# A change to a kernel

A Trainium2 kernel in raw Bass. Each change is traced through the code before it is run; then its result is given, and at the end why.

## The inputs

From the reference program:

~~~python
D_MODEL = 1024
BATCH = 1
SEQ = 512
DEPTH = 1
CTX_LEN = 256
GRID_W = 64
EPS = 1e-6
CHUNK = 128
A_GROUPS = 8
A_WIDTH = 1024
A_GROUP_DIM = A_WIDTH // A_GROUPS
N_HEADS = 16
N_KV_HEADS = 4
HEAD_DIM = 64
B_WIDTH = N_HEADS * HEAD_DIM
KV_WIDTH = N_KV_HEADS * HEAD_DIM
WINDOW = 128
BLOCK = 128
ROPE_BASE = 10000.0
N_EXPERTS = 16
CAPACITY_FACTOR = 2
D_EXPERT = 2048
OFF_U = 0
OFF_VA = OFF_U + A_WIDTH
OFF_Q = OFF_VA + A_WIDTH
OFF_K = OFF_Q + B_WIDTH
OFF_VB = OFF_K + KV_WIDTH
OFF_GATE = OFF_VB + KV_WIDTH
IN_COLS = OFF_GATE + 2 * D_MODEL
N_META = 16
N_DIR = 2
RWKV_HEADS = 8
RWKV_WIDTH = RWKV_HEADS * HEAD_DIM
DECAY_LORA = 64
ICL_LORA = 64
GATE_LORA = 160
LNX_EPS = 64e-5
ATTN_Q_HEADS = 8
ATTN_KV_HEADS = 2
ATTN_GROUP = ATTN_Q_HEADS // ATTN_KV_HEADS
ATTN_Q_WIDTH = ATTN_Q_HEADS * HEAD_DIM
ATTN_KV_WIDTH = ATTN_KV_HEADS * HEAD_DIM
Q_BLOCK = 128
ROPE_THETA = 10000.0
AXIS_DIM = HEAD_DIM // 2
AXIS_FREQS = AXIS_DIM // 2
D_FF = 4 * D_MODEL
NORM_EPS = 1e-6
def setup_inputs(seed=0):
    out = dict(first_inputs(seed))
    for name, value in second_inputs(seed + 1).items():
        if name != "x":
            out[name + "_2"] = value
    for name, value in third_inputs(seed + 2).items():
        if name != "x":
            out[name + "_3"] = value
    return out
def setup_inputs(seed=0):
    import zlib
    import numpy as np
    out = dict(_drawn_inputs(seed))
    spreads = {}
    factors = {'norm1_g': 2.829,
     'b_merge_gate': 8.0,
     'gmlp_ln_g': 4.497,
     'gmlp_ln_b': 8.0,
     'b_spatial': 8.0,
     'attn_sink': 64.0,
     'norm2_g': 3.139,
     'k_norm_g_2': 2.892,
     'pre_norm_3': 8.0,
     'post_norm_3': 8.0,
     'even_conv_b_3': 64.0,
     'ret_gn_3': 200.0,
     'q_a_norm_3': 8.0,
     'kv_a_norm_3': 8.0}
    for name, (base, spread) in spreads.items():
        noise = np.random.default_rng([zlib.crc32(name.encode()), seed]).standard_normal(out[name].shape)
        drawn = base * np.exp(spread * noise) if base else spread * noise
        out[name] = __import__('jax').numpy.asarray(drawn.astype(out[name].dtype))
    for name, factor in factors.items():
        out[name] = (out[name] * factor).astype(out[name].dtype)
    return out
~~~

## The kernel

This version passes the check below. Parts that the changes do not touch are left out, as marked.

~~~python
from contextlib import ExitStack, contextmanager
import numpy as np
import concourse.bass as bass
from concourse import mybir
ALU = mybir.AluOpType
ACT = mybir.ActivationFunctionType
AX = mybir.AxisListType
F32 = mybir.dt.float32
I32 = mybir.dt.int32
P = 128
D = 1024
KC = D // P
SEQ = 512
CTX = 256
META = 16
# ... lines 16 to 19 left out
EXPERTS, CAP, DFF = 16, 64, 2048
EXPERT_TILES = 12
# ... lines 22 to 25 left out
def common_constants():
    p = np.arange(P)
    ident = np.eye(P)
    ones = np.ones((P, P))
    head = (p[:, None] // 64 == p[None] // 64)
    rot16, rot32 = np.zeros((P, P)), np.zeros((P, P))
    for half, m in ((16, rot16), (32, rot32)):
# ... lines 33 to 51 left out
def first_constants():
    a = np.arange(P)
    neg = np.float32(-1e30)
    before = np.where(a[None] >= a[:, None], 0, neg)
    after = np.where(a[None] <= a[:, None], 0, neg)
    return [*grid_tables(), ("window", np.concatenate([before, np.zeros((P, P)), after, np.zeros((P, CTX))], 1)),
            ("late", np.concatenate([before, np.zeros((P, P + CTX))], 1)), ("iota", np.tile(np.arange(1, CAP + 1), (P, 1)))]
def second_constants():
    p, f = np.arange(P)[:, None] % LB, np.arange(LB)[None]
    before = [p < f, p > f]
# ... lines 62 to 82 left out
    return np.ascontiguousarray(np.concatenate([np.asarray(a, np.float32) for _, a in parts], 1))
def columns(parts):
    at, where = 0, {}
# ... lines 86 to 96 left out
    def __init__(self, sem):
        self.sem, self.base, self.sent = sem, 0, 0
    def add(self, by):
        self.sent += by
        return by
    def at(self, n):
        return self.base + n
# ... lines 104 to 107 left out
    def __init__(self, engine, count):
        self.engine, self.count = engine, count
# ... lines 110 to 112 left out
class Core:
    def __init__(self, nc, ctx, dram):
# ... lines 115 to 120 left out
        self.common = sb("common", [P, columns(common_constants())[1]])
        self.area = sb("area", [P, 2560])
        self.param = sb("param", [P, 232])
        self.mod = sb("mod", [P, 48, 2])
        self.gains = sb("gains", [P, 24])
        self.rstd = sb("rstd", [P, TOK2])
        self.small = sb("small", [P, 64])
        self.work = sb("work", [P, 2300])
        self.psum = ctx.enter_context(nc.psum_tensor("banks", [P, BANKS * 512], F32))
        self.bank = [self.psum[:, 512 * i:512 * i + 512] for i in range(BANKS)]
# ... lines 131 to 146 left out
        self.side = [{k: count(f"side{i}_{k}") for k in ("squared", "summed", "kept", "rooted", "inverse", "spread", "chunk", "shifted", "step")}
                     for i in range(6)]
        self.ada = {k: count(f"ada_{k}") for k in ("cleared", "silu", "rows", "turned")}
        self.mix = {k: count(f"mix_{k}") for k in ("row_sums", "row_sums_kept", "centred", "squared", "squares_added", "rooted", "scaled", "mixed", "mixed_read", "step")}
        self.ret = {k: count(f"retention_{k}") for k in ("keys_turned", "scored", "keys_read", "scores_read", "kv_full", "values_full", "state", "taken")}
# ... lines 152 to 157 stand in the diff
                           "values", "scan_full", "states", "taken", "step"))
        self.tile = [list(named(("pe_to_act", "pe_to_dve", "act_read", "dve_read", "dve_step", "pool_scaled", "pool_masked"), 16 + 7 * i).values())
                     for i in range(3)]
        self.seven = named(("product", "copied", "out11", "out12", "out21", "out22", "u2", "u3", "first", "second", "third", "fourth", "sums", "plain",
# ... lines 162 to 166 left out
        self.tiles, self.named, self.issued, self.done = [], {}, 0, 0
# ... lines 168 to 171 left out
    def c(self, area, name, rows=slice(0, P)):
        where, tensor = self.maps[area]
        a, b = where[name]
        return tensor[rows, a:b]
    def col(self, name, i, rows=slice(0, P)):
        at = self.pcols[name] + i
        return self.param[rows, at:at + 1]
    def use_params(self, which, at=0):
# ... lines 180 to 184 left out
    def plan(self, name, w, c0, c1, k0=0, k1=None, wide=SLOT_COLS):
# ... lines 186 to 210 left out
        self.slot, self.turn, self.before, last, turns = [], [], [], {}, [0] * slots
# ... lines 212 to 233 left out
    def ring_tile(self, n):
        return self.ring[self.slot[n]]
    def weight_ready(self, engine, n):
        landed = self.weight_in[self.slot[n]]
        engine.wait_ge(landed.sem, landed.at(16 * (self.turn[n] + 1)))
# ... lines 239 to 246 left out
class DenseStage:
    def __init__(self, core, jobs, banks=range(BANKS), before=(), lanes=(), loads=(), pool_too=False):
        self.pool_too, self.later = pool_too, 0
        self.core, self.banks, self.before, self.lanes, self.loads = core, list(banks), before, lanes, loads
        self.ready = {}
        self.emptied = {"act": core.read_act, "dve": core.read_dve}
        self.work, self.units, self.first = [], [], {}
        count, full, nb = {"act": 0, "dve": 0}, 0, len(self.banks)
        for name, groups_for in jobs:
            self.first[name] = len(self.units)
            for c0, cw, group in core.named[name]:
                todo = list(groups_for(c0, cw))
                gs = []
                for i, (m, nn, operands, by, evict, *post) in enumerate(todo):
# ... lines 261 to 263 left out
                    unit = dict(m=m, nn=nn, operands=operands, by=by, evict=evict, post=post[0] if post else None, nth=count[by],
                                used=group[-1][0] + 1 if last else None, full=full, bank=core.bank[self.banks[at % nb]],
# ... lines 266 to 273 left out
    def after(self, name, i, other, j, by=1):
# ... lines 275 to 277 left out
        sem = self.emptied[unit["by"]]
        engine.wait_ge(sem.sem, sem.at(unit["nth"]))
    def tensor(self, pe):
        core = self.core
        at = 0
# ... lines 283 to 306 left out
        core = self.core
# ... lines 308 to 315 left out
                                engine.wait_ge(core.weight_used.sem, u["used"])
# ... lines 317 to 337 left out
        core = self.core
# ... lines 339 to 372 left out
        core.nc.tensor.matmul(bank, core.c("common", "ident"), core.common[:, 0:512], start=True, stop=True)
# ... lines 374 to 394 left out
def units_of(x, tokens, read, by="act", post=None, first=0):
    def groups_for(c0, cw):
        for c in range(0, cw, P):
            m = min(P, cw - c)
            for t0, t1 in splits_of(tokens):
                ch = first + (c0 + c) // P
                yield (m, t1 - t0, lambda w, k, kk, c=c, m=m, t0=t0, t1=t1: (w[:, k, c:c + m], x(kk)[:, t0:t1]), by,
                       lambda eng, ps, ch=ch, t0=t0, t1=t1: read(eng, ps, ch, t0, t1),
# ... lines 403 to 409 left out
    def __init__(self, core, sems, x, kc, tokens, squares, out, gain, n, eps=1e-6, shift=None, square=None, post=None, banks=(0, 2, 6),
                 keep=None, root_at=32):
        self.parted, self.sums_ahead = False, False
        self.core, self.s, self.x, self.kc, self.tokens, self.squares, self.out = core, core.side[sems], x, kc, tokens, squares, out
        self.gain, self.n, self.eps, self.shift, self.square, self.post = gain, n, eps, shift, square, post
        self.wide = min(4, kc) if kc != 3 else 2
        self.early_root = tokens > CTX and kc == KC and square != "act"
        bank = lambda i: core.psum[:, 512 * i:]
        self.part, self.sums, self.spread = bank(banks[0])[:, 0:tokens], bank(banks[1]), bank(banks[2])[:, 0:tokens]
        self.keep = core.rstd[:, 0:tokens] if keep is None else keep
        self.root = core.small[:, root_at:root_at + 5]
    def ready(self, pe, k):
        sem = self.s["shifted" if self.shift else "chunk"]
# ... lines 423 to 433 left out
        core, s, mm, tokens = self.core, self.s, self.core.nc.tensor.matmul, self.tokens
        g, rows = self.wide, slice(0, 32 * self.wide)
        for k0, k1 in ((0, 4), (4, 6), (6, 8)) if self.sums_ahead else [(k0, min(k0 + g, self.kc)) for k0 in range(0, self.kc, g)]:
# ... lines 437 to 445 left out
        last.then_inc(s["summed"].sem, s["summed"].add(1))
        yield
        pe.wait_ge(s["kept"].sem, s["kept"].at(1))
        for i, (t0, m) in enumerate(token_tiles(tokens)):
            last = mm(self.sums[0:m, i:i + 1], self.keep[rows, t0:t0 + m], core.c("common", "first32")[rows], start=True, stop=True)
        last.then_inc(s["summed"].sem, s["summed"].add(1))
        yield
    def pe_spread(self, pe):
        core, s, mm, tokens = self.core, self.s, self.core.nc.tensor.matmul, self.tokens
# ... lines 455 to 459 left out
        last.then_inc(s["spread"].sem, s["spread"].add(1))
        yield
    def act_sums(self, act):
        core, s, nc, tokens = self.core, self.s, self.core.nc, self.tokens
# ... lines 464 to 468 left out
                nc.scalar.activation(self.squares[:, k, 0:tokens], self.x[:, k, 0:tokens], ACT.Square).then_inc(s["squared"].sem, s["squared"].add(1))
# ... lines 470 to 472 left out
        act.wait_ge(s["summed"].sem, s["summed"].at(1))
        nc.scalar.copy(self.keep[rows], self.part[rows]).then_inc(s["kept"].sem, s["kept"].add(1))
        yield
        act.wait_ge(s["summed"].sem, s["summed"].at(2))
        full, tail = tokens // P, tokens % P
        ins = root(core, self.root[:, 0:full], self.sums[:, 0:full], self.n, self.eps)
        if tail:
            ins = root(core, self.root[0:tail, full:full + 1], self.sums[0:tail, full:full + 1], self.n, self.eps)
        ins.then_inc(s["rooted"].sem, s["rooted"].add(1))
# ... lines 482 to 488 left out
                                     bias=self.shift(k)).then_inc(s["shifted"].sem, s["shifted"].add(1))
# ... lines 490 to 493 left out
        pe.wait_ge(self.s["squared"].sem, self.s["squared"].at(k + 1))
    def dve_sums(self, dve):
        core, s, nc, tokens = self.core, self.s, self.core.nc, self.tokens
# ... lines 497 to 502 left out
                nc.vector.tensor_tensor(self.squares[:, k, 0:tokens], of, of, ALU.mult).then_inc(s["squared"].sem, s["squared"].add(1))
        yield
        dve.wait_ge(s["rooted"].sem, s["rooted"].at(1))
        full, tail = tokens // P, tokens % P
        ins = nc.vector.reciprocal(self.root[:, 0:full], self.root[:, 0:full])
# ... lines 508 to 514 left out
        dve.wait_ge(s["spread"].sem, s["spread"].at(1))
# ... lines 516 to 523 left out
    def __init__(self, norm):
        self.pe, self.act, self.dve = norm.pe_sums, norm.act_sums, norm.dve_sums
class Modulate(Side):
    def __init__(self, norm, gain, shift):
        self.norm, self.gain, self.shift = norm, gain, shift
# ... lines 529 to 531 left out
    def dve(self, dve):
        norm = self.norm
        for k in range(norm.kc):
            at = norm.out[:, k, 0:norm.tokens]
            norm.core.nc.vector.tensor_scalar(at, at, self.gain(k), self.shift(k), ALU.mult, ALU.add).then_inc(norm.s["shifted"].sem, norm.s["shifted"].add(1))
        yield
    def ready(self, pe, k):
        pe.wait_ge(self.norm.s["shifted"].sem, self.norm.s["shifted"].at(k + 1))
class SquaresLanded(Side):
    def __init__(self, norm, landed, tables):
        self.norm, self.landed, self.tables = norm, landed, tables
    def pe(self, pe):
        yield
    def act(self, act):
        norm = self.norm
        self.landed(act)
        for k in range(norm.kc):
            norm.core.nc.scalar.activation(norm.squares[:, k, 0:norm.tokens], norm.x[:, k, 0:norm.tokens],
                                           ACT.Square).then_inc(norm.s["squared"].sem, norm.s["squared"].add(1))
# ... lines 551 to 557 left out
class NormRest(Side):
    def __init__(self, norm):
# ... lines 560 to 570 stand in the diff
        pe.wait_ge(self.s["chunk"].sem, self.s["chunk"].at(k + 1))
    def pe(self, pe):
# ... lines 573 to 590 stand in the diff
            last.then_inc(s["summed"].sem, s["summed"].add(1))
        yield
        pe.wait_ge(s["inverse"].sem, s["inverse"].at(1))
        if self.meta:
            mm(self.spread_meta, self.r_meta.broadcast_to([META, P]), ident[0:META, 0:META], start=True, stop=True)
        for to, r in ((self.both, self.r12), (self.first, self.r1)):
            for t in range(4):
                last = mm(to[:, t * P:(t + 1) * P], r[:, t:t + 1].broadcast_to([P, P]), ident, start=True, stop=True)
            last.then_inc(s["spread"].sem, s["spread"].add(1))
# ... lines 600 to 634 stand in the diff
        dve.wait_ge(s["spread"].sem, s["spread"].at(1))
        if self.meta:
            nc.vector.tensor_tensor(out, out, self.spread_meta.unsqueeze(1).broadcast_to([P, KC, META]), ALU.mult)
# ... lines 638 to 641 left out
class FirstNorm(Side):
    def __init__(self, norms, gain, x_free=None):
        self.norms, self.gain, self.s, self.x_free = norms, gain, norms.core.side[5], x_free
    def dve(self, dve):
# ... lines 646 to 648 left out
        for k in range(KC):
            dve.wait_ge(s["spread"].sem, s["spread"].at(2))
            ins = n.core.nc.vector.scalar_tensor_tensor(out=n.x[:, k, :], in0=n.x[:, k, :], scalar=self.gain(k), in1=n.first, op0=ALU.mult, op1=ALU.mult)
            if k == KC - 1:
                ins.then_inc(self.s["shifted"].sem, self.s["shifted"].add(1))
            yield
class Beside(Side):
    def __init__(self, side, other):
        self.side, self.other, self.ready = side, other, side.ready
# ... lines 658 to 660 left out
class NormAgain(Side):
    def __init__(self, core, sems, x, root, gain, out):
        self.core, self.s, self.x, self.gain, self.out = core, core.side[sems], x, gain, out
        self.r, self.r_meta = root[:, 4:8], root[0:META, 8:9]
        self.spread = core.psum[:, 7 * 512 - META:8 * 512]
# ... lines 666 to 668 left out
        core, s, mm, ident = self.core, self.s, self.core.nc.tensor.matmul, self.core.c("common", "ident")
# ... lines 670 to 672 left out
        last.then_inc(s["spread"].sem, s["spread"].add(1))
# ... lines 674 to 676 left out
        dve.wait_ge(s["spread"].sem, s["spread"].at(1))
# ... lines 678 to 681 left out
class HeadNorm(Side):
    def __init__(self, core, sems, x, chunks, tokens, squares, keep, sel, pick, per, n, eps, gain, out, banks, root, first=None,
                 after=None, scale=None, floor=None):
        self.after, self.scale, self.floor = after, scale, floor
        self.core, self.s, self.x, self.chunks, self.tokens, self.squares, self.keep = core, core.side[sems], x, chunks, tokens, squares, keep
        self.sel, self.pick, self.per, self.n, self.eps, self.gain, self.out, self.root = sel, pick, per, n, eps, gain, out, root
        self.groups = [range(c, min(c + 4, chunks)) for c in range(0, chunks, 4)]
        bank = lambda i: core.psum[:, 512 * i:]
        self.part, self.sums, self.spread = bank(banks[0])[:, 0:tokens], bank(banks[1]), [bank(b)[:, 0:tokens] for b in banks[2:]]
        self.first = first
        tiles = token_tiles(tokens)
        self.col = lambda t, c: (t * chunks + c) * per
    def pe(self, pe):
        core, s, mm, tokens, per = self.core, self.s, self.core.nc.tensor.matmul, self.tokens, self.per
        for i, cs in enumerate(self.groups):
            if i:
                pe.wait_ge(s["kept"].sem, s["kept"].at(i))
# ... lines 699 to 778 left out
    def __init__(self, core, sems, x, chunks, tokens, sel, n, banks):
        self.core, self.s, self.x, self.chunks, self.tokens, self.sel, self.n = core, core.side[sems], x, chunks, tokens, sel, n
        self.sums = [core.psum[:, 512 * b:512 * b + tokens] for b in banks]
# ... lines 782 to 802 left out
    def __init__(self, core, sems, x, chunks, tokens, rot, cos, sin, banks, tmp, first=None):
        self.core, self.s, self.x, self.chunks, self.tokens = core, core.side[sems], x, chunks, tokens
        self.rot, self.cos, self.sin, self.first, self.running = rot, cos, sin, first, {}
        self.turned = [core.psum[:, 512 * b:512 * b + tokens] for b in banks]
        self.tmp = tmp
# ... lines 808 to 834 left out
    def __init__(self, n):
        self.n = n
# ... lines 837 to 841 left out
    def __init__(self, side, n):
        self.side, self.n = side, n
# ... lines 844 to 850 left out
    def __init__(self, core, sems, x, out, chunks, tokens, banks, first):
        self.core, self.s, self.x, self.out, self.chunks, self.tokens, self.first = core, core.side[sems], x, out, chunks, tokens, first
        self.swapped = [core.psum[:, 512 * b:512 * b + tokens] for b in banks]
# ... lines 854 to 886 left out
def root(core, out, sums, n, eps):
    return core.nc.scalar.activation(out, sums, ACT.Sqrt, scale=1.0 / n, bias=core.eps[eps][0:out.shape[0]])
def root_ahead(core):
    root(core, core.small[:, 58:59], core.zero, 1, 1e-6)
# ... lines 891 to 899 left out
    def __init__(self, tensor, at):
        self.tensor, self.at = tensor, at
# ... lines 902 to 904 left out
def attention(core, pairs, scale, rows, probs, dv, base=0, gate=None, rest=None, beside=None):
# ... lines 906 to 913 left out
    turned, result = core.psum[:, 4 * 512:7 * 512], core.bank[7]
    TAIL, R = 1024, 1280
# ... lines 916 to 1076 left out
    def __init__(self, core, rows, bank, at, evicted, slots):
        self.core, self.rows, self.bank, self.at, self.evicted, self.slots = core, rows, bank, at, evicted, slots
# ... lines 1079 to 1095 left out
    def __init__(self, core, va, u, ws, bsB, mixed, consts, sums, square, banks, banks_free, u_ready, va_ready):
        self.banks_free = banks_free
        self.core, self.va, self.u, self.ws, self.bsB, self.mixed, self.consts, self.sums, self.square = core, va, u, ws, bsB, mixed, consts, sums, square
        self.banks, self.u_ready, self.va_ready = [core.bank[b] for b in banks], u_ready, va_ready
        self.mean, self.var = core.small[:, 24:28], core.small[:, 28:32]
# ... lines 1101 to 1185 left out
    def __init__(self, core, name, silu, kept, i):
        self.core, self.silu, self.kept, self.i = core, silu, kept, i
        self.last_tile = core.named[name][0][2][0][0]
# ... lines 1189 to 1215 left out
    def __init__(self, products, count, ready):
        self.products, self.count, self.inputs_ready = products, count, ready
# ... lines 1218 to 1237 left out
    def __init__(self, *regions):
        self.regions = list(regions)
    def __call__(self, n):
        return self.regions.pop(0)[:, 0:n]
def first_block(core):
# ... lines 1243 to 1292 left out
            def turn(i):
                pe.wait_ge(core.ada["rows"].sem, core.ada["rows"].at(i + 1))
                for c in range(4):
                    j = 4 * i + c
                    mm = nc.tensor.matmul(core.bank[1][:, 2 * j:2 * j + 2], rows_a[:, i, c * P:(c + 1) * P], core.c("common", "pick16")[:, 0:2],
                                          start=True, stop=True)
                return mm
# ... lines 1300 to 1450 left out
    squares = S3[:, :, 0:SEQ]
# ... lines 1452 to 1461 left out
    def added(dve, p):
# ... lines 1463 to 1486 left out
    gain, shift = core.gains[:, 16:24], core.mod[:, 24:32, 0]
# ... lines 1488 to 1500 left out
    def __init__(self, core, wr, gain, shift, gained, row, bank):
        self.core, self.s, self.wr, self.gain, self.shift, self.gained, self.row, self.bank = core, core.side[0], wr, gain, shift, gained, row, bank
# ... lines 1503 to 1517 left out
class Router(Side):
# ... lines 1519 to 1541 left out
    def pe(self, pe):
        core, nc, s, mm = self.core, self.core.nc, self.s, self.core.nc.tensor.matmul
        ones, ident, pick16, first32 = (core.c("common", name) for name in ("ones", "ident", "pick16", "first32"))
# ... lines 1545 to 1607 left out
    def dve(self, dve):
# ... lines 1609 to 1641 left out
        nc.vector.tensor_copy(self.least_wide, self.least.broadcast_to([EXPERTS, P])).then_inc(core.v2p.sem, core.v2p.add(1))
# ... lines 1643 to 1648 left out
        counted, kept = self.counted, self.kept_ties
# ... lines 1650 to 1659 left out
def experts(core, x, xtok, rank, aff, iota, gain, shift):
# ... lines 1661 to 1663 left out
    PAIRS, n0 = EXPERTS // 2, core.expert_tile
    by_tokens = lambda t: t.rearrange("p (t s) -> p t s", t=4)
    onehot, weighted = by_tokens(core.area[:, 1024:1536]), by_tokens(core.area[:, 1536:2048])
    spread = [core.work[:, 512 + 512 * i:1024 + 512 * i] for i in range(2)]
    sg, hid = core.work[:, 1536:2048], core.work[:, 0:512]
    xe = [flat[3][:, D * i:D * i + D].rearrange("p (k s) -> p k s", k=KC) for i in range(2)]
    hT = flat[3][:, 2 * D:3 * D].rearrange("p (f s) -> p f s", s=CAP)
# ... lines 1671 to 1676 stand in the diff
    masks = second_constants()
    core.place("second", masks, core.area)
    ahead_of = [(core.slab[0].rearrange("p (k t) -> p k t", k=KC)[:, :, 0:META], core.dram["meta"]),
# ... lines 1680 to 1684 left out
    squares = core.slab[6].rearrange("p (k t) -> p k t", k=KC)[:, :, 0:SEQ]
    with core.stage() as block:
# ... lines 1687 to 1694 left out
        def _(pe):
            mm = nc.tensor.matmul
            def gather(i, halves=range(2)):
                pe.wait_ge(moe["picked"].sem, moe["picked"].at(2 * i + 1))
                for half in halves:
                    if i >= 1:
                        if half == 0:
                            pe.wait_ge(moe["xe_act"].sem, moe["xe_act"].at(i))
                            pe.wait_ge(moe["spread_read"].sem, moe["spread_read"].at(i))
                        else:
                            pe.wait_ge(moe["xe_dve"].sem, moe["xe_dve"].at(i))
                    for c in range(4):
                        ch = 4 * half + c
# ... lines 1708 to 1711 left out
            def turn_onehot(i):
                pe.wait_ge(moe["picked"].sem, moe["picked"].at(2 * i + 2))
                pe.wait_ge(moe["xe_act"].sem, moe["xe_act"].at(i + 1))
# ... lines 1715 to 1720 stand in the diff
                for ch in range(KC):
                    g = KC * i + ch
                    if g >= 2:
                        pe.wait_ge(moe["added"].sem, moe["added"].at(g - 1))
                    mm(CB[g % 2][:, :], y[:, ch * P:(ch + 1) * P], spread[i % 2], start=True,
                       stop=True).then_inc(moe["comb_full"].sem, moe["comb_full"].add(1))
            def two_halves(n, out, lhsT, first, last):
# ... lines 1728 to 1733 left out
                ins.then_inc(used.sem, 1)
# ... lines 1735 to 1748 left out
            def turn(e, f):
                g = 2 * e + f
                pe.wait_ge(moe["hidden"].sem, moe["hidden"].at(g + 1))
                if g >= 1:
                    pe.wait_ge(moe["turned_read"].sem, moe["turned_read"].at(g))
                for c in range(4):
                    last = nc.tensor.transpose(T[:, c * P:(c + 1) * P], hid[:, c * P:(c + 1) * P], ident)
                last.then_inc(moe["turned"].sem, moe["turned"].add(1))
            def narrow(e, f):
                pe.wait_ge(moe["turned_read"].sem, moe["turned_read"].at(2 * e + f + 1))
                if f == 0 and e >= 1:
                    pe.wait_ge(moe["result_read"].sem, moe["result_read"].at(e))
                for d in (2 * f, 2 * f + 1):
                    two_halves(tile(e, 8 + d), Y, hT[:, 4 * d:4 * d + 4, :], d == 0, d == 3)
            for e in range(EXPERTS):
# ... lines 1764 to 1774 left out
                turn(e, 0)
                if e == 0:
                    turn_onehot(0)
# ... lines 1778 to 1787 stand in the diff
                act.wait_ge(moe["xe_full"].sem, moe["xe_full"].at(2 * i + 1))
                for k in range(4):
                    ins = nc.scalar.activation(xe[i % 2][:, k, :], XB[0][:, k * P:(k + 1) * P], ACT.Identity, scale=gain[:, k:k + 1], bias=shift[:, k:k + 1])
                ins.then_inc(moe["xe_act"].sem, moe["xe_act"].add(1))
            def keep_spread(i):
                act.wait_ge(moe["spread_full"].sem, moe["spread_full"].at(i + 1))
                nc.scalar.copy(spread[i % 2], XB[0][:, :]).then_inc(moe["spread_read"].sem, moe["spread_read"].add(1))
            def silu(e, f):
                act.wait_ge(used.sem, tile(e, 4 * f + 2))
# ... lines 1797 to 1799 left out
            def keep_turned(e, f):
                act.wait_ge(moe["turned"].sem, moe["turned"].at(2 * e + f + 1))
                nc.scalar.copy(hT[:, 8 * f:8 * f + 8, :].rearrange("p (f c) s -> p c f s", f=2),
                               T[:, :].rearrange("p (c f s) -> p c f s", c=4, f=2)).then_inc(moe["turned_read"].sem, moe["turned_read"].add(1))
            fetch(0)
            for e in range(EXPERTS):
# ... lines 1806 to 1812 left out
                if e == 0:
                    keep_spread(0)
# ... lines 1815 to 1823 stand in the diff
                mine = slice(2 * i, 2 * i + 2)
                by_expert = lambda t: t.rearrange("p t (e s) -> p t e s", e=2)
                all4 = lambda t: t[:, :, mine].unsqueeze(3).broadcast_to([P, 4, 2, CAP])
# ... lines 1827 to 1839 left out
            def hidden(e, f):
                dve.wait_ge(used.sem, tile(e, 4 * f + 4))
# ... lines 1842 to 1845 left out
            def result(e):
                i, s = e // 2, e % 2
                dve.wait_ge(used.sem, tile(e, EXPERT_TILES))
# ... lines 1849 to 1860 stand in the diff
                mu, own = (lambda name: core.param[:, core.pcols[name]:core.pcols[name] + 16]), core.small[:, 0:16]
# ... lines 1862 to 1867 left out
            def keys_of_second():
                keys = core.param[:, core.pcols["k_k"]:core.pcols["k_k"] + 4]
                dve.wait_ge(moe["xe_act"].sem, moe["xe_act"].at(PAIRS))
                dve.wait_ge(moe["xe_dve"].sem, moe["xe_dve"].at(PAIRS))
# ... lines 1872 to 1874 left out
            for e in range(EXPERTS):
# ... lines 1876 to 1881 left out
                    add(i - 1)
# ... lines 1883 to 1893 stand in the diff
def plan_second(core):
    d = core.dram
    core.plan("rwkv_gates", d["w_in_2"], 3 * RW, Q0)
    core.plan("rwkv_k", d["w_in_2"], RW, 2 * RW)
# ... lines 1898 to 1923 left out
class Gates(Side):
    def __init__(self, core, sems, z, weights, g, tokens, shifted):
        self.core, self.s, self.z, self.weights, self.g, self.tokens, self.shifted = core, core.side[sems], z, weights, g, tokens, shifted
        self.units = [(c, a, b) for c in range(4) for a, b in splits_of(tokens)]
# ... lines 1928 to 1938 left out
    def act(self, act):
# ... lines 1940 to 1945 left out
        for i, (c, a, b) in enumerate(self.units):
            act.wait_ge(s["summed"].sem, s["summed"].at(i + 1))
            nc.scalar.copy(self.g[:, c, a:b], self.core.bank[6 + i % 2][:, 0:b - a]).then_inc(s["chunk"].sem, s["chunk"].add(1))
# ... lines 1949 to 1952 left out
def second_block(core):
    nc, dram = core.nc, core.dram
    X, H, S2, S3, S4, S5, S6 = [s.rearrange("p (k t) -> p k t", k=KC) for s in core.slab]
# ... lines 1956 to 1959 left out
    small, gains = core.small, core.gains
    raw, z = [S2, S3], [S4, S5]
    own, shifted = small[:, 0:16], core.dve_step
# ... lines 1963 to 1973 left out
    keep_raw = lambda eng, ps, ch, t0, t1: nc.scalar.copy(raw[ch // KC][0:ps.shape[0], ch % KC, t0:t1], ps)
    lora = core.work[:, 0:2 * RW].rearrange("p (j c) -> p j c", j=2)
    g, gw = S6[:, 0:4], spare[:, 0:2, :]
# ... lines 1977 to 1983 stand in the diff
    gates = Gates(core, 1, S5, gw, g, T, gates_shifted)
# ... lines 1985 to 1990 left out
    unit_keys = HeadNorm(core, 2, S4[:, 4:8], 4, T, S6[:, 4:8], core.rstd[:, :], core.c("common", "halves32"), core.c("common", "pick8"), 2, 1, 0.0,
                         lambda c: gains[:, 16 + c:17 + c], S6[:, 4:8], (6, 5, 6), core.work[:, 2 * RW + 2 * WIDE:2 * RW + 2 * WIDE + 50],
                         first=lambda act, c: act.wait_ge(shifted.sem, shifted.at(3 * (5 + c))), scale=lambda c: core.col("k_k", c), floor=1e-12)
    keys_pe = unit_keys.pe
    def after_gates(pe):
        pe.wait_ge(gates.s["chunk"].sem, gates.s["chunk"].at(8))
        pe.wait_ge(first.s["shifted"].sem, first.s["shifted"].at(1))
# ... lines 1998 to 2143 left out
    added = lambda dve, p: nc.vector.tensor_tensor(pair_of(X, 2 * p), raw[p % 2], pair_of(X, 2 * p), ALU.add)
# ... lines 2145 to 2179 left out
    def __init__(self, core, parts, before=(), lanes=(), loads=(), banks=range(BANKS), pool_too=False):
        self.core, self.parts, self.before, self.lanes, self.loads, self.pool_too = core, parts, before, lanes, loads, pool_too
        self.last_tile = parts[-1].last_tile
        self.transfers, self.later = None, 1
        uses, done = [], {}
        for part in parts:
            done = part.follow(done, uses, part.banks or list(banks))
# ... lines 2187 to 2195 left out
class SevenProducts:
# ... lines 2197 to 2262 left out
    def product_done(self, engine, p, which):
# ... lines 2264 to 2266 left out
        else:
            before = sum(7 - pair[2] for pair in self.pairs[self.plain:p])
# ... lines 2269 to 2526 left out
    def __init__(self, core, name, x, norm, factor, pairs, steps, gain, gain_ready=None, scaled_before=False):
        self.core, self.x, self.norm, self.factor, self.pairs, self.steps = core, x, norm, factor, pairs, steps
        self.gain, self.gain_ready, self.scaled_before = gain, gain_ready, scaled_before
        self.tile = core.named[name][0][2][0][0]
# ... lines 2531 to 2534 left out
    def __init__(self, on_input):
        self.of = on_input
# ... lines 2537 to 2699 left out
    def __init__(self, region):
        self.region, self.at = region, 0
# ... lines 2702 to 2736 left out
    def __init__(self, homes):
        sizes = {"AR": 4 * WIDE, "BK": 4 * WIDE, "G": 2 * NBLK * 64, "H": 2 * NBLK * 64, "Rhat": 2 * WIDE, "Vp": WIDE, "PC": 2 * NBLK}
        m = {name: homes[name](size) for name, size in sizes.items()}
        self.AR, self.BK = (m[n].rearrange("p (d j t) -> p d j t", d=2, j=2) for n in ("AR", "BK"))
        self.G, self.Hs = (m[n].rearrange("p (d b c) -> p d b c", d=2, c=64) for n in ("G", "H"))
        self.Rhat, self.Vp = m["Rhat"].rearrange("p (d t) -> p d t", d=2), m["Vp"]
        self.PC = m["PC"].rearrange("p (d b) -> p d b", d=2)
class RwkvPiece:
    def __init__(self, core, m, slot, S4, S5, S6):
        self.core, self.m = core, m
        self.AR, self.BK, self.G, self.Hs, self.Rhat, self.Vp, self.PC = slot.AR, slot.BK, slot.G, slot.Hs, slot.Rhat, slot.Vp, slot.PC
        self.r, self.k, self.v, self.minus_kk = S4[:, m, :], S4[:, 4 + m, :], S5[:, m, :], S6[:, 4 + m, :]
        self.Z = S4[:, m, :]
# ... lines 2750 to 2788 left out
    def __init__(self, core, sems, w, bank):
        self.core, self.s, self.w, self.bank, self.running = core, core.side[sems], w, bank, {}
# ... lines 2791 to 2822 left out
    def __init__(self, core, w, p, lora, wd_ad, icl, t1, t2, goes_on, bank):
        self.core, self.w, self.p, self.lora, self.wd_ad, self.icl, self.t1, self.t2, self.goes_on, self.bank = (
            core, w, p, lora, wd_ad, icl, t1, t2, goes_on, bank)
        self.one_less = core.small[:, 16:20]
        self.halves = splits_of(TOK2)
# ... lines 2828 to 2957 left out
def recurrence(core, pieces, streams, factors, ahead):
    nc, ident, eye64 = core.nc, core.c("common", "ident"), core.c("common", "eye64")
    head = core.c("common", "head")
    T, L, LAST = TOK2, len(LEVELS), NBLK - 1
# ... lines 2962 to 3332 left out
    def __init__(self, core, sems, where, ang, loads):
        self.core, self.s, self.where, self.ang, self.loads = core, core.side[sems], where, ang, loads
        self.sin, self.cos = core.work[:, 1276:1788], core.work[:, 1788:2300]
# ... lines 3336 to 3375 left out
def third_block(core, out, on_x):
# ... lines 3377 to 3379 left out
    H, S2, S3, S4, S5, S6 = [s[:, :, 0:SEQ] for s in slabs[1:]]
# ... lines 3381 to 3403 left out
    kept = Retention(core, lambda pe: v3.pair_done(pe, 1), qk[:, 0:4], qk[:, 4:8], v, R)
# ... lines 3405 to 3442 left out
    def added(y, squares, i, **how):
# ... lines 3444 to 3455 left out
    turn = Rope(core, 4, kr, 1, SEQ, core.c("common", "rot32"), cos, sin, (7,), core.work[:, 0:512])
    normed_h = core.side[1]["chunk"]
    scratch = Carve(flat[5])
    summed = core.side[0]["step"]
# ... lines 3460 to 3483 left out
    turn = Rope(core, 0, qr, 4, SEQ, core.c("common", "rot32"), cos, sin, (6, 7), core.work[:, 0:512])
# ... lines 3485 to 3522 left out
    def __init__(self, core, values_ready, q, k, v, R):
        self.core, self.values_ready, self.q, self.k, self.v, self.R = core, values_ready, q, k, v, R
        c = lambda name: core.c("third", name)
        self.intra = c("intra").rearrange("p (m h i) -> p m h i", m=4, h=2)
        self.xi, self.zeta, self.gamma = c("xi").rearrange("p (m i) -> p m i", m=4), c("zeta"), c("gamma")
        self.kz = core.slab[5][:, 0:512]
        self.qx = core.slab[5][:, 512:1024].rearrange("p (m i) -> p m i", m=4)
        self.score = core.work[:, 0:D].rearrange("p (h m i) -> p h m i", h=2, m=4)
        self.state = core.rstd[:, 0:512].rearrange("p (m e) -> p m e", m=4)
        self.kv, self.scores, self.values = core.bank[3], core.bank[4:6], core.bank[6:8]
# ... lines 3533 to 3650 left out
def expert_tiles(x):
    wide = lambda w: w.reshape(EXPERTS, 2, 4, P, 2, D).transpose(0, 4, 1, 3, 2, 5)
# ... lines 3653 to 3659 stand in the diff
    x = {k: np.asarray(v) for k, v in inputs.items()}
    c2 = np.stack([x["c"].reshape(KC, P), x["c_ctx"].reshape(KC, P)], 1)
# ... lines 3662 to 3683 left out
~~~

## The check

Each version is built for the chip and then run in the instruction-level simulator with its race detector on. The run must end, and the outputs must be finite and agree with the reference within bounds. A version can fail by a data race, a semaphore race, a deadlock, NaN or inf, wrong values, a read of memory that it has not written, or a refusal by the build. The simulator fills memory that was never written with NaN and refuses most reads of bytes that still belong to an earlier tile. The race detector takes semaphore waits and drains, with what follows from them, as order. Queue order serves between TensorE's matmuls and transposes, except in the row-tile case below; on another engine it does not order a compute instruction's write after an earlier compute instruction's read, whatever the distance. It also counts as data races, when nothing orders them, two engines on one PSUM bank and 32-partition quadrant, reads included; two matmuls from different row tiles of one tiling mode into one bank and quadrant; and two Pool instructions in which different Q7 cores both read or both write the same 16 partitions, the cores being counted from each operand's start partition. A wait on an engine's compute instruction covers its earlier compute instructions. Most reads of SBUF or PSUM bytes last written under another tensor's name are refused, padding included.

## Change 1, to the kernel above

~~~diff
--- before.py
+++ after.py
@@ -152,6 +152,7 @@
         self.att = {k: count(f"att_{k}") for k in ("s_ready", "s_read", "m_ready", "e_ready", "n_ready", "t_ready", "t_read", "o_ready", "o_read")}
         self.moe = {k: count(f"moe_{k}") for k in ("picked", "xe_full", "xe_act", "xe_dve", "spread_full", "spread_read", "silu", "hidden", "turned",
                                                          "turned_read", "result_read", "comb_full", "added")}
+        self.moe.update(squared=self.side[2]["squared"], result_act=self.side[2]["kept"])
         turn = [count(f"of_this_stage{i}") for i in range(37)]
         named = lambda names, first=0: dict(zip(names, turn[first:]))
         self.rwkv = named(("gate_full", "gate_read", "padded", "cleared", "summed", "mixed", "powers", "ready", "weighed", "bonus_full", "bonus_read",
@@ -560,11 +561,12 @@
         norm.parted = True
         self.pe, self.act, self.dve, self.ready = norm.pe_spread, norm.act_shift, norm.dve_scale, norm.ready
 class TwoNorms(Side):
-    def __init__(self, core, sems, x, squares, gain_squared, gain, out, keeps, root, meta=None, banks=(0, 1, 2, 3, 5, 7)):
+    def __init__(self, core, sems, x, squares, gain_squared, gain, out, keeps, root, meta=None, banks=(0, 1, 2, 3, 5, 7), summed=False):
         self.core, self.s, self.x, self.squares, self.gain_squared, self.gain, self.out = core, core.side[sems], x, squares, gain_squared, gain, out
-        self.keeps, self.meta = keeps, meta
+        self.keeps, self.meta, self.summed = keeps, meta, summed
         of = [core.bank[b] for b in banks]
         self.part, self.sums, self.second = of[0:2], of[2], of[3]
+        self.sums_meta = core.bank[6][0:META, 0:1]
         self.first, self.both, self.spread_meta = of[4], of[5], core.bank[6][:, SEQ - META:SEQ]
         self.r1, self.r2, self.r_meta, self.r12 = root[:, 0:4], root[:, 4:8], root[0:META, 8:9], root[:, 12:16]
     def ready(self, pe, k):
@@ -573,18 +575,18 @@
         core, s, mm = self.core, self.s, self.core.nc.tensor.matmul
         ones, ident, first32 = core.c("common", "ones"), core.c("common", "ident"), core.c("common", "first32")
         weights = (lambda k: ones[:, 0:32], lambda k: self.gain_squared[:, k:k + 1].broadcast_to([P, 32]))
-        for k0 in (0, 4):
+        for k0 in () if self.summed else (0, 4):
             for part, w in zip(self.part, weights):
                 for k in range(k0, k0 + 4):
                     last = mm(part[32 * (k % 4):32 * (k % 4) + 32], w(k), self.squares[:, k, :], start=k0 == 0, stop=k0 == 4)
                 if k0:
                     last.then_inc(s["summed"].sem, s["summed"].add(1))
         yield
-        if self.meta:
-            pe.wait_ge(s["squared"].sem, s["squared"].at(1))
-            for k in range(KC):
-                mm(self.sums[0:META, 8:9], self.meta[3][:, k, :], ones[:, 0:1], start=k == 0, stop=k == KC - 1)
         for i, kept in enumerate(("kept", "shifted")):
+            if i and self.meta:
+                pe.wait_ge(s["squared"].sem, s["squared"].at(1))
+                for k in range(KC):
+                    mm(self.sums_meta, self.meta[3][:, k, :], ones[:, 0:1], start=k == 0, stop=k == KC - 1)
             pe.wait_ge(s[kept].sem, s[kept].at(1))
             for t in range(4):
                 last = mm((self.sums, self.second)[i][:, t:t + 1], self.keeps[i][:, t * P:(t + 1) * P], first32, start=True, stop=True)
@@ -600,35 +602,40 @@
         yield
     def act(self, act):
         core, s, nc = self.core, self.s, self.core.nc
-        root_ahead(core)
-        act.wait_ge(s["summed"].sem, s["summed"].at(1))
+        if not self.summed:
+            root_ahead(core)
+            act.wait_ge(s["summed"].sem, s["summed"].at(1))
         nc.scalar.copy(self.keeps[0], self.part[0]).then_inc(s["kept"].sem, s["kept"].add(1))
         yield
-        act.wait_ge(s["summed"].sem, s["summed"].at(3))
+        before = 0 if self.summed else 2
+        act.wait_ge(s["summed"].sem, s["summed"].at(before + 1))
+        root(core, self.r1, self.sums[:, 0:4], D, 1e-6).then_inc(s["rooted"].sem, s["rooted"].add(1))
         if self.meta:
-            root(core, self.r_meta, self.sums[0:META, 8:9], D, 1e-6)
-        root(core, self.r1, self.sums[:, 0:4], D, 1e-6).then_inc(s["rooted"].sem, s["rooted"].add(1))
+            act.wait_ge(s["summed"].sem, s["summed"].at(before + 2))
+            root(core, self.r_meta, self.sums_meta, D, 1e-6).then_inc(s["rooted"].sem, s["rooted"].add(1))
         act.wait_ge(s["shifted"].sem, s["shifted"].at(2))
         root(core, self.r2, self.r2, D, 1e-6).then_inc(s["rooted"].sem, s["rooted"].add(1))
         yield
     def dve(self, dve):
         s, nc = self.s, self.core.nc
         step = Chain(dve, s["step"])
+        if not self.summed:
+            dve.wait_ge(s["summed"].sem, s["summed"].at(2))
+        nc.vector.tensor_copy(self.keeps[1], self.part[1]).then_inc(s["shifted"].sem, s["shifted"].add(1))
         if self.meta:
             x, out, gain, squares = self.meta
             nc.vector.tensor_tensor(squares, x, x, ALU.mult).then_inc(s["squared"].sem, s["squared"].add(1))
             step(nc.vector.tensor_tensor(out, x, gain.unsqueeze(2).broadcast_to([P, KC, META]), ALU.mult))
-        dve.wait_ge(s["summed"].sem, s["summed"].at(2))
-        nc.vector.tensor_copy(self.keeps[1], self.part[1]).then_inc(s["shifted"].sem, s["shifted"].add(1))
         yield
         dve.wait_ge(s["rooted"].sem, s["rooted"].at(1))
         step(nc.vector.reciprocal(self.r1, self.r1))
         step(nc.vector.tensor_tensor(self.r2, self.r1, self.r1, ALU.mult))
-        dve.wait_ge(s["summed"].sem, s["summed"].at(4))
+        dve.wait_ge(s["summed"].sem, s["summed"].at(2 if self.summed else 4))
         nc.vector.tensor_tensor(self.r2, self.r2, self.second[:, 0:4], ALU.mult).then_inc(s["shifted"].sem, s["shifted"].add(1))
         if self.meta:
+            dve.wait_ge(s["rooted"].sem, s["rooted"].at(2))
             nc.vector.reciprocal(self.r_meta, self.r_meta)
-        dve.wait_ge(s["rooted"].sem, s["rooted"].at(2))
+        dve.wait_ge(s["rooted"].sem, s["rooted"].at(3 if self.meta else 2))
         step(nc.vector.reciprocal(self.r2, self.r2))
         nc.vector.tensor_tensor(self.r12, self.r1, self.r2, ALU.mult).then_inc(s["inverse"].sem, s["inverse"].add(1))
         yield
@@ -1671,6 +1678,7 @@
     y = flat[3][:, 3 * D:4 * D]
     G, U, T, Y = core.bank[0:4]
     XB, CB = core.bank[4:6], core.bank[6:8]
+    last_y, last_comb = (Y, T), (*CB, *XB)
     used = core.weight_used
     moe = core.moe
     tile = lambda e, j: n0 + e * EXPERT_TILES + j
@@ -1715,6 +1723,34 @@
                 for t in range(4):
                     last = nc.tensor.transpose(XB[0][:, t * P:(t + 1) * P], weighted[:, t, :], ident)
                 last.then_inc(moe["spread_full"].sem, moe["spread_full"].add(1))
+            def last_narrow(half, f):
+                pe.wait_ge(moe["turned_read"].sem, moe["turned_read"].at(2 * EXPERTS - 1 + f))
+                if half == 0 and f == 0:
+                    pe.wait_ge(moe["result_read"].sem, moe["result_read"].at(EXPERTS - 1))
+                n = tile(EXPERTS - 1, 8 + 2 * half + f)
+                core.weight_ready(pe, n)
+                w = core.ring_tile(n)
+                for k in range(KC):
+                    for c in range(2):
+                        ins = mm(last_y[half][64 * c:64 * c + CAP, 0:256], hT[:, KC * f + k, :], w[:, k, 256 * c:256 * c + 256],
+                                 start=f == 0 and k == 0, stop=f == 1 and k == KC - 1)
+                ins.then_inc(used.sem, 1)
+            def last_combine(chs):
+                for ch in chs:
+                    if ch % 4 == 0:
+                        pe.wait_ge(moe["result_read"].sem, moe["result_read"].at(EXPERTS + ch // 4))
+                        pe.wait_ge(moe["result_act"].sem, moe["result_act"].at(1 + ch // 4))
+                    if ch < 2 or ch >= 4:
+                        pe.wait_ge(moe["added"].sem, moe["added"].at(KC * (PAIRS - 1) + (ch - 1 if ch < 2 else ch - 3)))
+                    mm(last_comb[ch % 4][:, :], y[:, ch * P:(ch + 1) * P], spread[(PAIRS - 1) % 2], start=True,
+                       stop=True).then_inc(moe["comb_full"].sem, moe["comb_full"].add(1))
+            def sums_of_second(k0):
+                ones = core.c("common", "ones")[:, 0:32]
+                for k in range(k0, k0 + 4):
+                    pe.wait_ge(moe["squared"].sem, moe["squared"].at(k + 1))
+                    for j, weight in enumerate((ones, core.gains[:, k:k + 1].broadcast_to([P, 32]))):
+                        at = 32 * ((k + 2 * j) % 4)
+                        mm(core.bank[j][at:at + 32, :], weight, squares[:, k, :], start=k < 4, stop=k >= 4)
             def combine(i):
                 pe.wait_ge(moe["result_read"].sem, moe["result_read"].at(2 * i + 2))
                 pe.wait_ge(moe["spread_read"].sem, moe["spread_read"].at(i + 1))
@@ -1778,10 +1814,21 @@
                 if s == 1 and i + 1 < PAIRS:
                     turn_onehot(i + 1)
                 widen(e, 1, "up")
-                narrow(e, 0)
-                turn(e, 1)
-                narrow(e, 1)
-            combine(PAIRS - 1)
+                if e < EXPERTS - 1:
+                    narrow(e, 0)
+                    turn(e, 1)
+                    narrow(e, 1)
+            last_narrow(0, 0)
+            turn(EXPERTS - 1, 1)
+            last_narrow(0, 1)
+            pe.wait_ge(moe["spread_read"].sem, moe["spread_read"].at(PAIRS))
+            last_combine(range(0, 2))
+            last_narrow(1, 0)
+            last_combine(range(2, 4))
+            last_narrow(1, 1)
+            sums_of_second(0)
+            last_combine(range(4, KC))
+            sums_of_second(4)
         @block.scalar
         def _(act):
             def fetch(i):
@@ -1815,9 +1862,14 @@
                 if ahead:
                     keep_spread(i + 1)
                 keep_turned(e, 1)
+            root_ahead(core)
             for ch in range(KC):
+                if ch % 4 == 0:
+                    half = ch // 4
+                    act.wait_ge(used.sem, tile(EXPERTS - 1, 10 + 2 * half))
+                    nc.scalar.copy(y[64:64 + CAP, 512 * half:512 * half + 256], last_y[half][0:CAP, 0:256]).then_inc(moe["result_act"].sem, moe["result_act"].add(1))
                 act.wait_ge(moe["added"].sem, moe["added"].at(KC * (PAIRS - 1) + ch + 1))
-                nc.scalar.activation(squares[:, ch, :], x[:, ch, :], ACT.Square)
+                nc.scalar.activation(squares[:, ch, :], x[:, ch, :], ACT.Square).then_inc(moe["squared"].sem, moe["squared"].add(1))
         @block.vector
         def _(dve):
             def pick(i):
@@ -1849,12 +1901,16 @@
                 for half in range(2):
                     ins = nc.vector.tensor_copy(y[64 * s:64 * s + CAP, 512 * half:512 * half + 512], Y[64 * half:64 * half + CAP, :])
                 ins.then_inc(moe["result_read"].sem, moe["result_read"].add(1))
-            def add(i):
-                for ch in range(KC):
+            def last_result(half):
+                dve.wait_ge(used.sem, tile(EXPERTS - 1, 10 + 2 * half))
+                nc.vector.tensor_copy(y[64:64 + CAP, 512 * half + 256:512 * half + 512],
+                                      last_y[half][64:64 + CAP, 0:256]).then_inc(moe["result_read"].sem, moe["result_read"].add(1))
+            def add(i, chs=range(KC), comb=CB):
+                for ch in chs:
                     dve.wait_ge(moe["comb_full"].sem, moe["comb_full"].at(KC * i + ch + 1))
                     if i >= 1:
                         dve.wait_ge(moe["added"].sem, moe["added"].at(KC * (i - 1) + ch + 1))
-                    nc.vector.scalar_tensor_tensor(out=x[:, ch, :], in0=CB[ch % 2][:, :], scalar=core.mod[:, 40 + ch, 0:1], in1=x[:, ch, :],
+                    nc.vector.scalar_tensor_tensor(out=x[:, ch, :], in0=comb[ch % len(comb)][:, :], scalar=core.mod[:, 40 + ch, 0:1], in1=x[:, ch, :],
                                                    op0=ALU.mult, op1=ALU.add).then_inc(moe["added"].sem, moe["added"].add(1))
             def gains_of_second():
                 step = Chain(dve, core.dve_step)
@@ -1883,11 +1939,14 @@
                 if ahead:
                     fetch(i + 1)
                 hidden(e, 1)
-                result(e)
+                if e < EXPERTS - 1:
+                    result(e)
                 if e == 0:
                     gains_of_second()
             keys_of_second()
-            add(PAIRS - 1)
+            for half in range(2):
+                last_result(half)
+                add(PAIRS - 1, range(4 * half, 4 * half + 4), last_comb)
 RW, LORA = 512, 64
 Q0, K0, G0 = 1952, 2464, 2720
 DECAY_SCALE = -float(np.exp(-0.5))
@@ -1977,7 +2036,7 @@
     meta_gain = core.param[:, core.pcols["mix_g"]:core.pcols["mix_g"] + KC]
     norms = TwoNorms(core, 0, X[:, :, META:], S6[:, :, 0:SEQ], gains[:, 0:8], gains[:, 8:16], H[:, :, META:],
                      [core.rstd[:, 0:SEQ], core.slab[4][:, 0:SEQ]], small[:, 32:48],
-                     (X[:, :, 0:META], H[:, :, 0:META], meta_gain, core.work[:, 2 * RW:2 * RW + KC * META].rearrange("p (k t) -> p k t", k=KC)))
+                     (X[:, :, 0:META], H[:, :, 0:META], meta_gain, core.work[:, 2 * RW:2 * RW + KC * META].rearrange("p (k t) -> p k t", k=KC)), summed=True)
     loads = [(lora[:, 0], dram["decay_w2"]), (lora[:, 1], dram["icl_a2"]), (gw[:, 0], dram["gate_w2"][0:P]), (gw[0:32, 1], dram["gate_w2"][P:P + 32])]
     def gates_shifted(act):
         act.wait_ge(shifted.sem, shifted.at(3 * 4))
@@ -3653,7 +3712,10 @@
     gate, up = wide(x["w_exp_gate"][0]), wide(x["w_exp_up"][0])
     down = x["w_exp_down"][0].reshape(EXPERTS, 4, 4, P, D).transpose(0, 1, 3, 2, 4)
     tiles = np.concatenate([gate[:, 0], up[:, 0], gate[:, 1], up[:, 1], down], 1)
-    return np.ascontiguousarray(tiles).reshape(EXPERTS * EXPERT_TILES, P, 4 * D)
+    tiles = np.ascontiguousarray(tiles).reshape(EXPERTS * EXPERT_TILES, P, 4 * D)
+    by_columns = x["w_exp_down"][0][-1].reshape(2, KC, P, 2, 512).transpose(3, 0, 2, 1, 4)
+    tiles[-4:] = by_columns.reshape(4, P, 4 * D)
+    return tiles
 def laid_out(inputs):
     chunks = lambda a: np.ascontiguousarray(np.asarray(a).reshape(-1, P).T)
     tokens = lambda a: np.ascontiguousarray(np.asarray(a).reshape(-1, KC, P).transpose(2, 1, 0))
~~~

### Trace

1. Inventory, in diff order.
   - `moe` gains `squared` and `result_act`, aliases of `side[2]`.
   - `TwoNorms` gains `summed`; `sums_meta` moves to bank 6 column 0; its PE, ACT and DVE orders and counts change.
   - `experts` gains `last_y` = banks 3, 2 and `last_comb` = banks 6, 7, 4, 5.
   - New PE functions are `last_narrow`, `last_combine` and `sums_of_second`; the last iteration is split.
   - ACT gains `root_ahead`, two copies into `y`, and increments on the squares.
   - DVE gains `last_result` and a split `add`.
   - `second_block` passes `summed=True`; the host relays the last four tiles.

2. Does the weight layout match the new use? `reshape(2, KC, P, 2, 512).transpose(3, 0, 2, 1, 4)` gives (half, f, p, k, column). Tile 8+2·half+f therefore holds rows 1024f+128k+p and columns 512·half onward. `last_narrow` pairs it with `hT[:, KC * f + k, :]`. The old tile d with `hT[:, 4d:4d+4]` used the same row numbering. `tiles[-4:]` are tiles 8 to 11 of expert 15, and the row size 4·D equals KC·512. The values match.

3. `last_narrow` accumulation. c=0 writes partitions 0–63 and c=1 writes 64–127, columns 0:256. Each starts once, at f=0, k=0. The Trainium skill's PSUM page clears bits per bank and quadrant, so the two groups do not clear each other. `turn(15,1)` between f=0 and f=1 touches bank 2, not bank 3. The sums stay intact.

4. Waits of `last_narrow`. (0,0) waits `turned_read` 31, which is 2·15+0+1, and `result_read` 15, so `result(14)` has left bank 3. (0,1) waits 32. (1,0) then overwrites T in bank 2, whose last reader is `keep_turned(15,1)`, increment 32, already waited for. Each call adds 1 to `used`. The readers wait `tile(15,10)` after tiles 8 and 9, and `tile(15,12)` after 10 and 11. These agree.

5. ACT reads `last_y[half][0:64]` and DVE reads `[64:128]` of the same bank, possibly at once. Is that a bank conflict? The quadrants are 0–1 and 2–3, disjoint, and the same PSUM page allows it. In `y` they write columns 512·half to +256 and +256 to +512, also disjoint.

6. ACT is a new writer of `y[64:128]`. Could `combine(6)` still be reading it, or DVE's `result(13)` be writing it? ACT waits `used` from `last_narrow(0,1)`, which follows `combine(6)` in PE order, its adds being 55 and 56. PE had waited `result_read` 15, which covers `result(13)`. Both accesses are ordered. For half 1, `last_combine(0..3)` reads only columns 0:512 while columns 512 on are written.

7. `last_combine`.
   - ch 0 and 1: `added` 55 and 56; banks 6 and 7 were last used by g=54 and 55, whose adds are 55 and 56.
   - ch 2, bank 4: its last reader is `keep_spread(7)`, covered by `spread_read` 8.
   - ch 3, bank 5: its last reader is DVE's `fetch(7)`. PE waited `result_read` 16, a later DVE instruction, which covers it.
   - ch 4: 56+1=57, the add of ch 0 in bank 6. ch 7: 60, the add of ch 3 in bank 5.
   - `result_read` 16 and 17 are the two `last_result` calls after 15 `result` calls; `result_act` is 1 and 2.

8. Can PE, ACT and DVE block each other? PE combines 0,1, narrows (1,0), combines 2,3, narrows (1,1), then waits `squared` 1 to 4. DVE runs `last_result(0)`, adds 57–60, then `last_result(1)`. ACT copies half 0, squares 0–3, then copies half 1 after `tile(15,12)`, already issued. PE then finds 17 and 2, combines 4–7 with `added` 57–60 available, and DVE adds 61–64. `squared` reaches 8 and `sums_of_second(4)` finishes. No cycle appears.

9. `sums_of_second` writes banks 0 and 1. G and U were last read by `silu(15,1)` and `hidden(15,1)`; `turn(15,1)` waited `hidden` 32, and hidden consumes the silu result. Bank 0 uses quadrant k%4 and bank 1 uses (k+2)%4, with k<4 starting each quadrant and k≥4 adding. The rotated quadrants still total the same under `first32`, which contracts all 128 rows. `gains[:, 0:8]` is what the earlier `TwoNorms` PE code read with no wait at its stage start, so it precedes that stage; the lines of `gains_of_second` that would write it at e=0 are left out. `squares` is the same view of slab 6 as `S6[:, :, 0:SEQ]`.

10. `TwoNorms` with `summed=True`. PE: `kept` 1, then sums in bank 2 give `summed` 1; meta after `squared` 1; `shifted` 1, then bank 3 gives `summed` 2. ACT: waits 1, `rooted` 1; waits 2, `rooted` 2 for meta; `shifted` 2, `rooted` 3. DVE: `rooted` 1, `summed` 2, `shifted` 2, `rooted` 2, then 3, then `inverse`. Each wait has its increment earlier along the chain.

11. Does moving the meta sum create a conflict? It writes bank 6 column 0 while ACT may read bank 2, a different bank. ACT reads `sums_meta` only after `summed` 2, which covers the meta matmuls. `spread_meta` in bank 6 comes after `inverse`, hence after `rooted` 2. With `summed=False` and no meta the waits become 3, 4 and `rooted` 2, the old numbers.

12. Do the first unguarded reads of banks 0 and 1 in the second stage hold? They rest on the boundary between stages, whose code is left out; x and the gains cross it the same way. A filler matmul `matmul(bank, ident, common[:, 0:512])` exists, and its bank is in left-out lines. No printed line puts it on bank 0 or 1 before `keeps` is copied. PE reuses those banks only after `kept` 1 and `shifted` 1.

13. The aliased `side[2]` counters use `base` per stage; `unit_keys` uses side 2 in the next stage only, by the printed lines. `root_ahead` writes `small[:, 58:59]`; printed users of `small` in `experts` take 0:16. No clash is visible.

14. Weighing. Every new count resolves and no cycle or unordered pair was found. The riskiest access is the carried partial sums in banks 0 and 1, guarded at write by `hidden` 32 and at reuse by `pe.wait_ge(s[kept].sem, s[kept].at(1))`. The forecast is a pass, with left-out stage code as the remaining doubt.

Verdict before the run: it passes the check (chance of passing: 80 in 100).

### Result

The version passed the check. It also gave the right result on a Trainium2 chip.

## Why change 1 passed

A near version failed with a data race:

~~~text
PsumBankConflict: PSUM bank conflict (core 0): Activation READ(banks) and the earlier DVE READ(banks) both use PSUM bank 3, partitions 0-31, and nothing orders them: the earlier instruction is DVE instruction #1024 and engine Activation is only synchronized with DVE instructions through #1020.
Prior Instruction I-9592 : DVE TensorTensor wait:S[side0_summed]>=5 out=[dt.float32@small_set+36:[[64, 128], [1, 4]]] in=[dt.float32@small_set+36:[[64, 128], [1, 4]], dt.float32@banks_set+1536:[[4096, 128], [1, 4]]] op=AluOpType.mult  update:S[side0_shifted]++1
[cut]
~~~

From that version to this one:

~~~diff
--- before.py
+++ after.py
@@ -567,5 +567,5 @@
         of = [core.bank[b] for b in banks]
         self.part, self.sums, self.second = of[0:2], of[2], of[3]
-        self.sums_meta = self.second[0:META, 8:9]
+        self.sums_meta = core.bank[6][0:META, 0:1]
         self.first, self.both, self.spread_meta = of[4], of[5], core.bank[6][:, SEQ - META:SEQ]
         self.r1, self.r2, self.r_meta, self.r12 = root[:, 0:4], root[:, 4:8], root[0:META, 8:9], root[:, 12:16]
~~~

The tight place is the metadata sum in `TwoNorms`. PE writes it between the two sets of token sums, and `summed` 2 announces both it and the sums in `self.second`, bank 3.

That increment releases two engines. ACT passes `act.wait_ge(s["summed"].sem, s["summed"].at(before + 2))` and reads `self.sums_meta`. DVE passes its wait for 2 and reads `self.second[:, 0:4]`. With `summed=True`, `before` is 0, so both wait for 2 and nothing orders the reads.

`self.sums_meta = core.bank[6][0:META, 0:1]` keeps them apart. The near version had `self.second[0:META, 8:9]`, which is bank 3. Its message names DVE TensorTensor I-9592 reading `banks_set+1536`, bank 3's first column, with `wait:S[side0_summed]>=5`, and an Activation read of bank 3, partitions 0-31. The ACT instruction is cut from the message; it is likely the root of `r_meta`. The 5 is likely 2 over a base of 3.

The rule comes from the message and the check. The Trainium skill's PSUM page agrees: two engines on one bank and quadrant collide, even on different columns and even when both only read.

Bank 6's later user, `spread_meta`, follows `inverse`, which needs `rooted` 3.

The trace in hindsight. The forecast was right. Step 11 came nearest: it found bank 6 free and placed `spread_meta` after the ACT read, but compared the metadata write only with "ACT may read bank 2". It never set the ACT read of `sums_meta` beside the DVE read of bank 3, both released by `summed` 2. Step 10 lists both waits without pairing them.

Step 6 is false in "its adds being 55 and 56": `combine(6)` covers g 48 to 55, whose adds are 49 to 56. Its ordering conclusion stands.

Steps 7 (bank 5's reader in `fetch`), 9 (`gains`, the silu read), 12 (stage boundary, filler bank) and 13 (`base`) rested partly on left-out lines. The pass settles those doubts for the simulator, and the correct chip run agrees.

To carry over. When a change moves a PSUM result or the increment that announces it, list every engine which that increment releases and the bank and quadrant each then reads. Two unordered reads of one PSUM bank and quadrant by different engines conflict even at different columns.
